# A change to a kernel

A Trainium2 kernel in Tile. Each change is traced through the code before it is run; then its result is given, and at the end why.

## The reference

~~~python
import math
import jax, jax.numpy as jnp
from jax import lax
import numpy as np
D_MODEL = 1024
BATCH = 1
SEQ = 2048
DEPTH = 1
D_CONV = 512
CONV_K = 3
N_HEADS = 8
HEAD_DIM = 64
D_ATTN = N_HEADS * HEAD_DIM
N_IDX_HEADS = 8
IDX_DIM = 64
TOPK_MAX = 256
Q_BLOCK = 128
N_BUCKETS = 32
MAX_EXACT = 16
MAX_DISTANCE = 128
D_FF = -(-8 * D_MODEL // (3 * 256)) * 256
EPS = 1e-6
PROJ_SIZES = (
    D_CONV, D_CONV, D_CONV,
    D_ATTN, HEAD_DIM, HEAD_DIM,
    N_IDX_HEADS * IDX_DIM, IDX_DIM,
    N_IDX_HEADS,
    D_MODEL, D_MODEL,
)
N_PROJ = int(sum(PROJ_SIZES))
PROJ_SPLITS = [int(v) for v in np.cumsum(PROJ_SIZES)[:-1]]
kernel_name = "hybrid_shortconv_dsa_gated_block"
def rms_norm(x, g):
    xf = x.astype(jnp.float32)
    y = xf * lax.rsqrt(jnp.mean(xf * xf, axis=-1, keepdims=True) + EPS)
    return (y * g.astype(jnp.float32)).astype(x.dtype)
def rel_bucket(dist):
    n = jnp.maximum(dist, 0)
    large = MAX_EXACT + (jnp.log(jnp.maximum(n, 1).astype(jnp.float32) / MAX_EXACT)
                         / math.log(MAX_DISTANCE / MAX_EXACT)
                         * (N_BUCKETS - MAX_EXACT)).astype(jnp.int32)
    large = jnp.minimum(large, N_BUCKETS - 1)
    return jnp.where(n < MAX_EXACT, n, large)
def short_conv_mixer(gate_b, gate_c, x_a, conv_w):
    u = gate_c * x_a
    rhs = conv_w[:, None, :].astype(u.dtype)
    y = lax.conv_general_dilated(u, rhs, window_strides=(1,), padding=[(CONV_K - 1, 0)],
                                 dimension_numbers=("NWC", "WIO", "NWC"),
                                 feature_group_count=D_CONV)
    return gate_b * y
def dsa_attention(q, k, v, iq, ik, iw, rel_bias):
    bsz, seq_len = q.shape[0], q.shape[1]
    k_top = min(TOPK_MAX, seq_len // 4)
    n_blk = seq_len // Q_BLOCK
    iw = iw * (N_IDX_HEADS ** -0.5 * IDX_DIM ** -0.5)
    s_pos = jnp.arange(seq_len, dtype=jnp.int32)
    t_blocks = s_pos.reshape(n_blk, Q_BLOCK)
    def to_blocks(a):
        return jnp.moveaxis(a.reshape(bsz, n_blk, Q_BLOCK, *a.shape[2:]), 1, 0)
    gather = jax.vmap(lambda arr, ind: arr[ind])
    def block_fn(args):
        q_b, iq_b, iw_b, t_b = args
        dots = jnp.einsum("bthd,bsd->bths", iq_b, ik)
        score = jnp.einsum("bth,bths->bts", iw_b, jax.nn.relu(dots)).astype(jnp.float32)
        causal = s_pos[None, :] <= t_b[:, None]
        score = jnp.where(causal[None], score, -jnp.inf)
        _, idx = lax.top_k(score, k_top)
        valid = idx <= t_b[None, :, None]
        k_sel = gather(k, idx)
        v_sel = gather(v, idx)
        logits = jnp.einsum("bthd,btkd->bhtk", q_b, k_sel).astype(jnp.float32) * (HEAD_DIM ** -0.5)
        bias = rel_bias[rel_bucket(t_b[None, :, None] - idx)]
        logits = logits + jnp.moveaxis(bias, -1, 1).astype(jnp.float32)
        logits = jnp.where(valid[:, None], logits, -jnp.inf)
        p = jax.nn.softmax(logits, axis=-1).astype(v.dtype)
        o = jnp.einsum("bhtk,btkd->bthd", p, v_sel)
        return o.reshape(bsz, Q_BLOCK, D_ATTN)
    out = lax.map(block_fn, (to_blocks(q), to_blocks(iq), to_blocks(iw), t_blocks))
    return jnp.moveaxis(out, 0, 1).reshape(bsz, seq_len, D_ATTN)
def setup_inputs(seed: int = 0) -> dict:
    key = jax.random.key(seed)
    ks = jax.random.split(key, 16)
    f32 = jnp.float32
    nrm = lambda k, shape, scale: jax.random.normal(k, shape, f32) * scale
    return {
        "x": nrm(ks[0], (BATCH, SEQ, D_MODEL), 1.0),
        "g_mix": 1.0 + nrm(ks[1], (DEPTH, D_MODEL), 0.02),
        "w_in": nrm(ks[2], (DEPTH, D_MODEL, N_PROJ), D_MODEL ** -0.5),
        "b_gate": nrm(ks[3], (DEPTH, 2 * D_MODEL), 0.02),
        "conv_w": nrm(ks[4], (DEPTH, CONV_K, D_CONV), CONV_K ** -0.5),
        "w_branch_a": nrm(ks[5], (DEPTH, D_CONV, D_MODEL), D_CONV ** -0.5),
        "w_branch_b": nrm(ks[6], (DEPTH, D_ATTN, D_MODEL), D_ATTN ** -0.5),
        "w_out": nrm(ks[7], (DEPTH, D_MODEL, D_MODEL), D_MODEL ** -0.5),
        "rel_bias": nrm(ks[8], (N_BUCKETS, N_HEADS), 0.5),
        "g_ffn": 1.0 + nrm(ks[9], (DEPTH, D_MODEL), 0.02),
        "w_ffn_gate": nrm(ks[10], (DEPTH, D_MODEL, D_FF), D_MODEL ** -0.5),
        "w_ffn_up": nrm(ks[11], (DEPTH, D_MODEL, D_FF), D_MODEL ** -0.5),
        "w_ffn_down": nrm(ks[12], (DEPTH, D_FF, D_MODEL), D_FF ** -0.5),
        "g_final": 1.0 + nrm(ks[13], (D_MODEL,), 0.02),
    }
def reference(x, g_mix, w_in, b_gate, conv_w, w_branch_a, w_branch_b, w_out, rel_bias,
              g_ffn, w_ffn_gate, w_ffn_up, w_ffn_down, g_final):
    bsz, seq_len, _ = x.shape
    for layer in range(DEPTH):
        h = rms_norm(x, g_mix[layer])
        proj = h @ w_in[layer]
        (c_b, c_c, c_x, q, k, v, iq, ik, iw, g_a, g_b) = jnp.split(proj, PROJ_SPLITS, axis=-1)
        y_a = short_conv_mixer(c_b, c_c, c_x, conv_w[layer]) @ w_branch_a[layer]
        attn = dsa_attention(q.reshape(bsz, seq_len, N_HEADS, HEAD_DIM), k, v,
                             iq.reshape(bsz, seq_len, N_IDX_HEADS, IDX_DIM), ik, iw, rel_bias)
        y_b = attn @ w_branch_b[layer]
        gates = jax.nn.sigmoid(jnp.concatenate([g_a, g_b], axis=-1) + b_gate[layer])
        merged = gates[..., :D_MODEL] * y_a + gates[..., D_MODEL:] * y_b
        x = x + merged @ w_out[layer]
        h2 = rms_norm(x, g_ffn[layer])
        x = x + (jax.nn.silu(h2 @ w_ffn_gate[layer]) * (h2 @ w_ffn_up[layer])) @ w_ffn_down[layer]
    return rms_norm(x, g_final)
_drawn_inputs = setup_inputs
def setup_inputs(seed=0):
    import zlib
    import numpy as np
    out = dict(_drawn_inputs(seed))
    spreads = {}
    factors = {'b_gate': 8.0, 'rel_bias': 3.096, 'g_ffn': 4.255, 'g_final': 2.743}
    for name, (base, spread) in spreads.items():
        noise = np.random.default_rng([zlib.crc32(name.encode()), seed]).standard_normal(out[name].shape)
        drawn = base * np.exp(spread * noise) if base else spread * noise
        out[name] = __import__('jax').numpy.asarray(drawn.astype(out[name].dtype))
    for name, factor in factors.items():
        out[name] = (out[name] * factor).astype(out[name].dtype)
    return out
~~~

## The kernel

This version passes the check below. Parts that the changes do not touch are left out, as marked.

~~~python
import math
from contextlib import ExitStack
import numpy as np
import concourse.bass as bass
import concourse.tile as tile
from concourse import mybir
from concourse.masks import make_identity
F32 = mybir.dt.float32
F32R = mybir.dt.float32r
BF16 = mybir.dt.bfloat16
F16 = mybir.dt.float16
I32 = mybir.dt.int32
U8 = mybir.dt.uint8
I8 = mybir.dt.int8
AF = mybir.ActivationFunctionType
ALU = mybir.AluOpType
PSUM = bass.MemoryType.PSUM
DRAM = bass.MemoryType.DRAM
P = 128
L = 2048
D = 1024
KT = D // P
NB = L // P
CH = 512
NC = L // CH
NH = 8
# ... lines 27 to 29 left out
NEG = -1e30
EPS = 1e-6
# ... lines 32 to 40 stand in the diff
    out, s = [], 0
    for i in range(parts):
        w = (blocks - s + (parts - i) - 1) // (parts - i)
        out.append((s * P, w * P))
        s += w
    return out
def trunk_kernel(tc, x, g_mix, w_in, b_gate, conv_w, w_a, w_b, w_out, rel_bias,
# ... lines 48 to 50 left out
    const = root.enter_context(tc.tile_pool(name="const", bufs=1))
    dram = root.enter_context(tc.tile_pool(name="dram", bufs=1, space=DRAM))
    def pool(stack, name, bufs=1, **kw):
        return stack.enter_context(tc.tile_pool(name=name, bufs=bufs, reuse_waits="tile", **kw))
    IQ = [dram.tile([NH, P, CH], F32R, name=f"IQ{c}") for c in range(NC)]
    QS = [dram.tile([NH, P, CH], F32R, name=f"QS{c}") for c in range(NC)]
    KS = [dram.tile([2, P, CH], F32R, name=f"KS{c}") for c in range(NC)]
    VS = [dram.tile([4, P, P], F32R, name=f"VS{c}") for c in range(NC)]
    YT = [dram.tile([512, CH], F32, name=f"YT{c}") for c in range(NC)]
# ... lines 60 to 65 stand in the diff
    ones = const.tile([P, 64], F32, name="ones")
    nc.gpsimd.memset(ones, 1.0)
    nhalf = const.tile([P, 1], F32, name="nhalf")
    nc.gpsimd.memset(nhalf, -0.5)
    cmin = const.tile([P, P], F32, name="cmin")
    nc.gpsimd.memset(cmin, 3e38)
    nc.gpsimd.affine_select(out=cmin, in_=cmin, compare_op=ALU.is_ge, fill=-3e38, base=0,
                            pattern=[[-1, P]], channel_multiplier=1)
    cadd = const.tile([P, 2 * P], BF16, name="cadd")
# ... lines 75 to 77 left out
    vecT = const.tile([P, 28], F32, name="vecT")
    bg = const.tile([P, 16], F32, name="bg")
    sbound = const.tile([P, NB], F32, name="sbound")
    for b in range(NB):
        nc.gpsimd.memset(sbound[:, b:b + 1], 0.5 - (2 * TOPK - (b + 1) * P))
# ... lines 83 to 88 stand in the diff
    def split_w(hi, lo, raw, lo_eng):
        nc.scalar.activation(hi, raw, AF.Copy)
        lo_eng.tensor_tensor(lo, raw, hi.bitcast(F32), op=ALU.subtract)
    def rms_h(xt, h, gB, small, sq):
        ss = small.tile([P, 1], F32, name="ss", tag="ss", bufs=3)
        nc.scalar.activation(sq, xt, AF.Square, accum_out=ss)
        ms = small.tile([P, 1], F32, name="ms", tag="ms", bufs=3)
        nc.gpsimd.tensor_scalar(ms, ss, 1.0 / D, EPS, op0=ALU.mult, op1=ALU.add)
        rs = small.tile([P, 1], F32, name="rs", tag="rs", bufs=3)
        nc.gpsimd.tensor_tensor(rs, ms, nhalf, op=ALU.pow)
        nc.vector.scalar_tensor_tensor(h, xt, rs, gB, op0=ALU.mult, op1=ALU.mult)
    def transpose_h(h, hi, lo, pool_, tag, o):
        for kk in range(0, KT, 4):
            tp = pool_.tile([P, CH], F32, name=tag, tag=tag)
            for j in range(4):
                nc.tensor.transpose(tp[:, j * P:(j + 1) * P], h[:, (kk + j) * P:(kk + j + 1) * P], ident)
            tv = tp.rearrange("p (k t) -> p k t", k=4)
            nc.scalar.activation(hi[:, kk:kk + 4, o:o + P], tv, AF.Copy)
            nc.vector.tensor_tensor(lo[:, kk:kk + 4, o:o + P], tv, hi[:, kk:kk + 4, o:o + P].bitcast(F32),
                                    op=ALU.subtract)
    def mm3(ps, whi, wlo, xhi, xlo, start, stop):
        nc.tensor.matmul(ps, whi, xhi, start=start, stop=False)
        nc.tensor.matmul(ps, whi, xlo, start=False, stop=False)
        nc.tensor.matmul(ps, wlo, xhi, start=False, stop=stop)
    a_stack = ExitStack()
    hTp = pool(a_stack, "hTp")
    hThi, hTlo = [], []
    for c in range(NC):
        hThi.append(hTp.tile([P, KT, CH], F32R, name=f"hThi{c}"))
        hTlo.append(hTp.tile([P, KT, CH], F32R, name=f"hTlo{c}"))
    IKH = hTp.tile([P, L], F32R, name="IKH")
    IKL = hTp.tile([P, L], F32R, name="IKL")
    small = pool(a_stack, "smallA")
    wp = pool(a_stack, "wpA")
    fp = pool(a_stack, "fpA")
    tk = pool(a_stack, "tk", side="right")
    mmp = pool(a_stack, "mmA", bufs=4, space=PSUM)
    scp = pool(a_stack, "scA", bufs=3, space=PSUM)
    tpp = pool(a_stack, "tpA", bufs=1, space=PSUM)
    def load_win(c0, m):
        hi, lo = [], []
        for k0 in range(0, KT, 4):
            raw = wp.tile([P, 4, P], F32, name="raw", tag="raw", bufs=2)
            nc.sync.dma_start(out=raw[:, :, 0:m],
                              in_=w_in[0, k0 * P:(k0 + 4) * P, c0:c0 + m].rearrange("(k p) m -> p k m", p=P))
            hi.append(wp.tile([P, 4, P], F32R, name="whi", tag="whi", bufs=3))
            lo.append(wp.tile([P, 4, P], F32R, name="wlo", tag="wlo", bufs=3))
# ... lines 136 to 142 stand in the diff
            for k in range(KT):
                mm3(ps[0:m], hi[k // 4][:, k % 4, 0:m], lo[k // 4][:, k % 4, 0:m], hThi[c][:, k, :], hTlo[c][:, k, :],
                    k == 0, k == KT - 1)
            evac(c, ps)
    def f2(shape=(P, CH), dtype=F32):
        return fp.tile(list(shape), dtype, name="f2", tag="f2", bufs=4)
# ... lines 149 to 153 left out
    def evac_ik(c, ps):
        cs = slice(c * CH, (c + 1) * CH)
# ... lines 156 to 158 left out
        tp = tpp.tile([P, CH], F32, name="tp", tag="tp")
# ... lines 160 to 174 left out
    def evac_kv(c, ps):
# ... lines 176 to 181 left out
        nc.scalar.copy(v[0:64], ps[64:128])
        tp = tpp.tile([P, CH], F32, name="tp", tag="tp")
        for j in range(4):
            nc.tensor.transpose(tp[:, j * 64:(j + 1) * 64], v[0:64, j * P:(j + 1) * P], ident[0:64, 0:64])
        vs = f2((P, 4, P), F32R)
        tv = tp[:, 0:256].rearrange("p (j d) -> p j d", d=64)
# ... lines 188 to 199 stand in the diff
                nc.tensor.matmul(sc[:, 0:w], iqb[:, h, :], IKL[:, s0:s0 + w], start=False, stop=True)
                r = tk.tile([P, CH], F32, name="r", tag="r", bufs=2)
# ... lines 202 to 219 stand in the diff
        neg = tiny("neg" + e, I32)
        nc.vector.tensor_scalar(neg, cnt, float(TOPK), -1.0, op0=ALU.is_lt, op1=ALU.mult)
        c = tiny("c" + e, I32)
        nc.vector.tensor_scalar(c, neg, 1 << 30, None, op0=ALU.bitwise_xor)
        for bit in range(30, 30 - bits, -1):
            cnt = count(ALU.is_ge, xs, c.bitcast(F32), n, e)
# ... lines 226 to 231 left out
    def refine(b, xs, n, c):
        e = "s"
# ... lines 234 to 246 stand in the diff
            nc.scalar.activation(g, sm, AF.Sign, bias=sbound[:, b:b + 1])
            if k < 23:
                n2 = tiny("nc", F32)
                nc.scalar.activation(n2, g, AF.Identity, scale=st[:, k:k + 1], bias=nc_)
# ... lines 251 to 254 left out
        nc.vector.scalar_tensor_tensor(up2, up, -1.0, nc_, op0=ALU.mult, op1=ALU.subtract)
        cnt = count(ALU.is_ge, xs, up2, n, e)
        dn = tiny("dn", F32)
        nc.vector.tensor_scalar(dn, cnt, float(TOPK), st[:, 22:23], op0=ALU.is_lt, op1=ALU.mult)
        r = tiny("res", F32)
# ... lines 260 to 266 stand in the diff
            thr = refine(b, S[:, 0:n], n, descend(S[:, 0:n], n, e, 8))
        else:
            thr = descend(S[:, 0:n], n, e, 31).bitcast(F32)
        cnt = count(ALU.is_gt, S[:, 0:n], thr, n, e)
        need = tiny("need" + e, F32)
        nc.vector.tensor_scalar(need, cnt, -1.0, float(TOPK), op0=ALU.mult, op1=ALU.add)
# ... lines 273 to 281 stand in the diff
            nc.vector.tensor_copy(prev, cs[:, w - 1:w])
            nc.vector.scalar_tensor_tensor(eq[:, 0:w], cs[:, 0:w], need, eq[:, 0:w], op0=ALU.is_le, op1=ALU.mult)
# ... lines 284 to 297 stand in the diff
        vecs = px.tile([28, P], F32, name="vecs")
        nc.sync.dma_start(out=vecs[0:16], in_=b_gate[0].rearrange("(r c) -> r c", c=P))
        nc.sync.dma_start(out=vecs[16:28], in_=conv_w[0].rearrange("j (r c) -> (j r) c", c=P))
        vp = tpp.tile([P, CH], F32, name="tp", tag="tp")
# ... lines 302 to 307 stand in the diff
                nc.sync.dma_start(out=xt, in_=x[0, i * P:(i + 1) * P, :])
                sq = px.tile([P, D], U8, name="sq", tag="sq", bufs=1)
                rms_h(xt, xt, gB, small, sq)
                transpose_h(xt, hThi[c], hTlo[c], scp, "sc", i % 4 * P)
            proj(C_IK, 72, evac_ik, (c,))
# ... lines 313 to 323 stand in the diff
            nc.scalar.activation(g, ps, AF.Tanh, bias=bg[:, j:j + 1], scale=0.5)
            nc.sync.dma_start(out=GT[c][j * P:(j + 1) * P, :], in_=g)
        return evac
    def conv_tile(ch):
# ... lines 328 to 334 stand in the diff
                nc.scalar.copy(U[:, o:o + CH], ps)
            def evac_x(c, ps):
                o = 2 + c % 2 * CH
                nc.vector.tensor_tensor(U[:, o:o + CH], ps, U[:, o:o + CH], op=ALU.mult)
            def evac_b(c, ps):
                y = f2()
# ... lines 341 to 345 left out
                nc.vector.tensor_tensor(y, ps, y, op=ALU.mult)
                nc.sync.dma_start(out=YT[c][ch * P:(ch + 1) * P, :], in_=y)
            cks = (2 * half, 2 * half + 1)
            proj(C_C + ch * P, P, evac_c, cks)
            proj(C_X + ch * P, P, evac_x, cks)
            if half == 0:
# ... lines 352 to 515 stand in the diff
                nc.gpsimd.tensor_tensor(ta, ta, tb, op=ALU.add)
                split_w(mg[i][0][:, j, :], mg[i][1][:, j, :], ta, nc.gpsimd)
        for tt in range(8):
            xt = x2p.tile([P, D], F32, name="x2", tag="x2", bufs=8)
# ... lines 520 to 570 stand in the diff
                ghi, glo = col_tile(w_g, f)
                uhi, ulo = col_tile(w_u, f)
                for i in range(2):
                    g = gup.tile([P, CH], F32, name="gu", tag="gu")
                    for k in range(KT):
                        mm3(g, ghi[:, k, :], glo[:, k, :], hT[i][0][:, k, :], hT[i][1][:, k, :], k == 0, k == KT - 1)
                    u = gup.tile([P, CH], F32, name="gu", tag="gu")
# ... lines 578 to 584 left out
                raw = raw4()
# ... lines 586 to 590 left out
            for tt in range(8):
                i, o = divmod(tt * P, CH)
                for n in range(2):
                    ns = slice(n * CH, (n + 1) * CH)
                    ps = dnp.tile([P, CH], F32, name="dn", tag="dn")
                    for e in range(2):
# ... lines 597 to 603 stand in the diff
            h = raw4()
            rms_h(x2[tt], h, gF, small, h)
# ... lines 606 to 612 stand in the diff
    large = 16 + (np.log(np.maximum(n, 1).astype(np.float32) / np.float32(16)) / np.float32(math.log(8.0))
                  * np.float32(16)).astype(np.int32)
    bucket = np.where(n < 16, n, np.minimum(large, NBUCKETS - 1))
    sel = np.zeros((NBUCKETS, 384), np.float32)
# ... lines 617 to 622 left out
def kernel(**inputs):
# ... lines 624 to 627 left out
    for name in _INS + ["bucket_selector"]:
        a = _bucket_selector() if name == "bucket_selector" else np.ascontiguousarray(inputs[name])
        arrays[f"in_{name}_dram"] = a
        args.append(nc.dram_tensor(f"in_{name}_dram", a.shape, mybir.dt.from_np(a.dtype), kind="ExternalInput").ap())
    args.append(nc.dram_tensor("out_0_dram", (1, L, D), F32, kind="ExternalOutput").ap())
# ... lines 633 to 636 left out
~~~

## The check

Each version is built for the chip and then run in the instruction-level simulator with its race detector on. The run must end, and the outputs must be finite and agree with the reference within bounds. A version can fail by a data race, a semaphore race, a deadlock, NaN or inf, wrong values, a read of memory that it has not written, or a refusal by the build. The simulator fills memory that was never written with NaN and refuses most reads of bytes that still belong to an earlier tile. Tile gives a tile its slot at its first write; tiles of one tag take their slots in the order in which the code first writes them, while other ready work may be reordered; a deadlock over slots is found when the kernel is built. The race detector takes semaphore waits and drains, with what follows from them, as order. Queue order serves between TensorE's matmuls and transposes, except in the row-tile case below; on another engine it does not order a compute instruction's write after an earlier compute instruction's read, whatever the distance. It also counts as data races, when nothing orders them, two engines on one PSUM bank and 32-partition quadrant, reads included; two matmuls from different row tiles of one tiling mode into one bank and quadrant; and two Pool instructions in which different Q7 cores both read or both write the same 16 partitions, the cores being counted from each operand's start partition. A wait on an engine's compute instruction covers its earlier compute instructions. Most reads of SBUF or PSUM bytes last written under another tensor's name are refused, padding included.

## Change 1, to the kernel above

~~~diff
--- before.py
+++ after.py
@@ -32,9 +32,6 @@
 C_B, C_C, C_X, C_Q, C_K, C_IQ, C_IK, C_GA = 0, 512, 1024, 1536, 2048, 2176, 2688, 2760
 NBUCKETS = 32
 LOW = 1 << 20
-def _mark(nc, label):
-    MARKS.append((int(nc.get_next_instruction_name().split("-")[1]), label))
-MARKS = []
 def cut(n):
     blocks = n // P
     parts = -(-blocks // 4)
@@ -60,6 +57,7 @@
     AT = [dram.tile([512, CH], F32, name=f"AT{c}") for c in range(NC)]
     GT = [dram.tile([2 * D, CH], F32, name=f"GT{c}") for c in range(NC)]
     MS = [dram.tile([P, (b + 1) * P], BF16, name=f"MS{b}") for b in range(NB)]
+    SD = [dram.tile([P, (b + 1) * P], F32, name=f"SD{b}") for b in range(NB)]
     BS = dram.tile([P, NH, 384], F32, name="BS")
     ident = const.tile([P, P], F32, name="ident")
     make_identity(nc, ident)
@@ -83,6 +81,10 @@
     pows = const.tile([P, 24], F32, name="pows")
     for k in range(24):
         nc.gpsimd.memset(pows[:, k:k + 1], -(2.0 ** -(k + 1)))
+    zero = const.tile([P, 1], F32, name="zero")
+    nc.gpsimd.memset(zero, 0.0)
+    zerob = const.tile([P, 1], BF16, name="zerob")
+    nc.gpsimd.memset(zerob, 0.0)
     iwT = const.tile([P, NB, NH], F32, name="iwT")
     def bcast(ap):
         return bass.AP(ap.tensor, ap.offset, [[0, P], [1, D]])
@@ -136,7 +138,6 @@
             split_w(hi[-1][:, :, 0:m], lo[-1][:, :, 0:m], raw[:, :, 0:m], nc.gpsimd)
         return hi, lo
     def proj(c0, m, evac, chunks=range(NC)):
-        _mark(nc, f'proj{c0}')
         hi, lo = load_win(c0, m)
         for c in chunks:
             ps = mmp.tile([P, CH], F32, name="mm", tag="mm")
@@ -188,12 +189,12 @@
         nc.scalar.activation(vs[:, :, 0:64], tv, AF.Copy)
         nc.vector.tensor_tensor(vs[:, :, 64:128], tv, vs[:, :, 0:64].bitcast(F32), op=ALU.subtract)
         nc.sync.dma_start(out=VS[c].rearrange("j p d -> p j d").bitcast(F32), in_=vs.bitcast(F32))
-    def score(b, S):
-        _mark(nc, f'score{b}')
-        iqb = fp.tile([P, NH, P], F32R, name="iqb", tag="iqb", bufs=1)
+    def score(b):
+        iqb = fp.tile([P, NH, P], F32R, name="iqb", tag="iqu", bufs=1)
         c, o = divmod(b * P, CH)
         nc.gpsimd.dma_start(out=iqb, in_=IQ[c][:, :, o:o + P].rearrange("h p t -> p h t"))
         for s0, w in cut((b + 1) * P):
+            acc = tk.tile([P, CH], F32, name="acc", tag="acc", bufs=2)
             for h in range(NH):
                 sc = scp.tile([P, CH], F32, name="sc", tag="sc")
                 nc.tensor.matmul(sc[:, 0:w], iqb[:, h, :], IKH[:, s0:s0 + w], start=True, stop=False)
@@ -202,18 +203,21 @@
                 nc.scalar.activation(r[:, 0:w], sc[:, 0:w], AF.Relu)
                 wv = iwT[:, b, h:h + 1]
                 if h == 0:
-                    nc.vector.tensor_scalar(S[:, s0:s0 + w], r[:, 0:w], wv, None, op0=ALU.mult)
+                    nc.vector.tensor_scalar(acc[:, 0:w], r[:, 0:w], wv, None, op0=ALU.mult)
                 else:
-                    nc.vector.scalar_tensor_tensor(S[:, s0:s0 + w], r[:, 0:w], wv, S[:, s0:s0 + w],
+                    nc.vector.scalar_tensor_tensor(acc[:, 0:w], r[:, 0:w], wv, acc[:, 0:w],
                                                    op0=ALU.mult, op1=ALU.add)
-        d = S[:, b * P:(b + 1) * P]
-        nc.vector.tensor_tensor(d, d, cmin, op=ALU.min)
+            if s0 + w == (b + 1) * P:
+                nc.vector.tensor_tensor(acc[:, w - P:w], acc[:, w - P:w], cmin, op=ALU.min)
+            nc.sync.dma_start(out=SD[b][:, s0:s0 + w], in_=acc[:, 0:w])
+    TK = {"p": tk, "len": 8 * P}
     def tiny(name, dtype, bufs=2):
-        return tk.tile([P, 1], dtype, name=name, tag="t_" + name, bufs=bufs)
+        return TK["p"].tile([P, 1], dtype, name=name, tag="t_" + name, bufs=bufs)
     def count(op, xs, thr, n, e):
-        junk = (tk if e == "v" else tkb).tile([P, L], I8, name="junk" + e, tag="junk" + e, bufs=1)
+        junk = TK["p"].tile([P, TK["len"]], I8, name="junk" + e, tag="junk" + e, bufs=1)
         cnt = tiny("cnt" + e, F32)
-        nc.vector.tensor_scalar(junk[:, 0:n], xs, thr, None, op0=op, op1=ALU.add, accum_out=cnt)
+        nc.vector.scalar_tensor_tensor(junk[:, 0:n], xs, thr, zerob.broadcast_to([P, n]), op0=op, op1=ALU.bypass,
+                                       accum_out=cnt)
         return cnt
     def descend(xs, n, e, bits):
         cnt = count(ALU.is_ge, xs, 0.0, n, e)
@@ -234,13 +238,13 @@
         E = tiny("E", I32, 1)
         nc.vector.tensor_scalar(E, c, 0x7F800000, None, op0=ALU.bitwise_and)
         E = E.bitcast(F32)
-        st = tk.tile([P, 24], F32, name="st", tag="st", bufs=1)
+        st = TK["p"].tile([P, 24], F32, name="st", tag="st", bufs=1)
         nc.vector.tensor_scalar(E, E, 2.0 ** -126, None, op0=ALU.max)
         nc.vector.tensor_scalar(st, pows, E, None, op0=ALU.mult)
         nc_ = tiny("nc", F32)
         nc.vector.tensor_scalar(nc_, c.bitcast(F32), -1.0, None, op0=ALU.mult)
         for k in range(1, 24):
-            sg = tkb.tile([P, L], I8, name="junks", tag="junks", bufs=1)
+            sg = TK["p"].tile([P, TK["len"]], I8, name="junks", tag="junks", bufs=1)
             sm = tiny("sm", F32)
             nc.scalar.activation(sg[:, 0:n], xs, AF.Sign, bias=nc_, accum_out=sm)
             g = tiny("g", F32)
@@ -260,7 +264,6 @@
         nc.vector.tensor_tensor(r, up2, dn, op=ALU.add)
         return r
     def topk(b, S, sign_engine):
-        _mark(nc, f'topk{b}')
         n = (b + 1) * P
         e = "s" if sign_engine else "v"
         if sign_engine:
@@ -273,9 +276,9 @@
         prev = 0.0
         for s0, w in cut(n):
             sl = S[:, s0:s0 + w]
-            eq = tk.tile([P, CH], BF16, name="eq", tag="eq", bufs=1)
-            cs = tk.tile([P, CH], F16, name="cs", tag="cs", bufs=1)
-            mk = tk.tile([P, CH], BF16, name="mk", tag="mk", bufs=1)
+            eq = TK["p"].tile([P, CH], BF16, name="eq", tag="eq", bufs=1)
+            cs = TK["p"].tile([P, CH], F16, name="cs", tag="cs", bufs=1)
+            mk = TK["p"].tile([P, CH], BF16, name="mk", tag="mk", bufs=1)
             nc.vector.tensor_scalar(eq[:, 0:w], sl, thr, None, op0=ALU.is_equal)
             nc.vector.tensor_tensor_scan(cs[:, 0:w], eq[:, 0:w], eq[:, 0:w], prev, ALU.add, ALU.bypass)
             prev = tiny("last" + e, F32)
@@ -284,14 +287,12 @@
             nc.vector.scalar_tensor_tensor(eq[:, 0:w], sl, thr, eq[:, 0:w], op0=ALU.is_gt, op1=ALU.add)
             nc.scalar.activation(mk[:, 0:w], eq[:, 0:w], AF.Copy, scale=-NEG, bias=NEG)
             nc.sync.dma_start(out=MS[b][:, s0:s0 + w], in_=mk[:, 0:w])
-    def index_block(b):
-        if b % 2:
-            S = tk.tile([P, L], F32, name="SA", tag="SA", bufs=1)
-        else:
-            S = tkb.tile([P, 15 * P], F32, name="SB", tag="SB", bufs=1)
-        score(b, S)
+    def select_block(b, sign_engine):
         with tc.high_priority(offset=-LOW):
-            topk(b, S, b % 2 == 0)
+            tag = "SB" if sign_engine else "SA"
+            S = TK["p"].tile([P, TK["len"]], F32, name=tag, tag=tag, bufs=1)
+            nc.sync.dma_start(out=S[:, 0:(b + 1) * P], in_=SD[b])
+            topk(b, S, sign_engine)
     with tc.tile_pool(name="px", bufs=1, side="right") as px:
         gB = px.tile([P, D], F32, name="gB")
         nc.sync.dma_start(out=gB, in_=bcast(g_mix[0]))
@@ -302,6 +303,18 @@
         nc.tensor.transpose(vp[:, 0:28], vecs, ident[0:28, 0:28])
         nc.vector.tensor_copy(vecT, vp[:, 0:28])
         nc.vector.tensor_scalar(bg, vp[:, 0:16], 0.5, None, op0=ALU.mult)
+        rbt = px.tile([NBUCKETS, NH], F32, name="rbt")
+        nc.sync.dma_start(out=rbt, in_=rel_bias)
+        oht = px.tile([NBUCKETS, 384], F32, name="oht")
+        nc.sync.dma_start(out=oht, in_=onehot)
+        rbb = fp.tile([NBUCKETS, NH, P], F32, name="rbb", tag="iqu", bufs=1)
+        nc.vector.tensor_copy(rbb, rbt[:, :, None].broadcast_to([NBUCKETS, NH, P]))
+        for h in range(NH):
+            bp = mmp.tile([P, CH], F32, name="mm", tag="mm")
+            nc.tensor.matmul(bp[:, 0:384], rbb[:, h, :], oht, start=True, stop=True)
+            bsb = f2()
+            nc.scalar.copy(bsb[:, 0:384], bp[:, 0:384])
+            nc.sync.dma_start(out=BS[:, h, :], in_=bsb[:, 0:384])
         for c in range(NC):
             for i in range(4 * c, 4 * c + 4):
                 xt = px.tile([P, D], F32, name="xt", tag="xt", bufs=2)
@@ -313,11 +326,14 @@
             for j in range(4):
                 proj(C_IQ + j * P, P, evac_heads(j, IQ, 1.0), (c,))
             proj(C_K, P, evac_kv, (c,))
-    tkb = pool(a_stack, "tkb", side="right")
-    for b in range(2, NB):
-        index_block(b)
+    for b in range(2, 6):
+        score(b)
+        select_block(b, False)
     for j in range(4):
         proj(C_Q + j * P, P, evac_heads(j, QS, 0.125))
+        score(6 + j)
+        if j < 2:
+            select_block(6 + j, False)
     def evac_gate(j):
         def evac(c, ps):
             g = f2()
@@ -328,7 +344,7 @@
         carry = small.tile([P, 2], F32, name="carry", tag="carry", bufs=2)
         nc.gpsimd.memset(carry, 0.0)
         for half in range(2):
-            U = tkb.tile([P, 2 + 2 * CH], F32, name="U", tag="U", bufs=1)
+            U = fp.tile([P, 2 + 2 * CH], F32, name="U", tag="iqu", bufs=1)
             nc.vector.tensor_copy(U[:, 0:2], carry)
             def evac_c(c, ps):
                 o = 2 + c % 2 * CH
@@ -352,164 +368,161 @@
                 carry = small.tile([P, 2], F32, name="carry", tag="carry", bufs=2)
                 nc.vector.tensor_copy(carry, U[:, 2 * CH:2 * CH + 2])
             proj(C_B + ch * P, P, evac_b, cks)
+    for j in range(6):
+        proj(C_GA + j * P, P, evac_gate(j))
+        score(10 + j)
     for ch in range(4):
         conv_tile(ch)
-        for j in range(4 * ch, 4 * ch + 4):
-            proj(C_GA + j * P, P, evac_gate(j))
+    for j in range(6, 16):
+        proj(C_GA + j * P, P, evac_gate(j))
     a_stack.close()
-    b_stack = ExitStack()
-    _mark(nc, 'B0')
-    kvp = pool(b_stack, "kvB")
-    ap = pool(b_stack, "apB")
-    lgp = pool(b_stack, "lgB", bufs=2, space=PSUM)
-    tpb = pool(b_stack, "tpB", bufs=2, space=PSUM)
-    pvp = pool(b_stack, "pvB", bufs=1, space=PSUM)
-    rp = pool(b_stack, "rB", bufs=1, space=PSUM)
-    biasT = kvp.tile([P, NH, 256], F32, name="biasT")
-    zero = kvp.tile([P, 1], F32, name="zero")
-    nc.gpsimd.memset(zero, 0.0)
-    KH = kvp.tile([P, L], F32R, name="KH")
-    KL = kvp.tile([P, L], F32R, name="KL")
-    V = kvp.tile([P, NB, P], F32R, name="V")
-    rbt = kvp.tile([NBUCKETS, NH], F32, name="rbt")
-    nc.sync.dma_start(out=rbt, in_=rel_bias)
-    oht = kvp.tile([NBUCKETS, 384], F32, name="oht")
-    nc.sync.dma_start(out=oht, in_=onehot)
-    rbb = ap.tile([NBUCKETS, NH, P], F32, name="rbb", tag="q", bufs=2)
-    nc.vector.tensor_copy(rbb, rbt[:, :, None].broadcast_to([NBUCKETS, NH, P]))
-    for h in range(NH):
-        bp = lgp.tile([P, 2 * CH], F32, name="lg", tag="lg")
-        nc.tensor.matmul(bp[:, 0:384], rbb[:, h, :], oht, start=True, stop=True)
-        bsb = ap.tile([P, 2 * CH], F32, name="MB", tag="MB", bufs=4)
-        nc.scalar.copy(bsb[:, 0:384], bp[:, 0:384])
-        nc.sync.dma_start(out=BS[:, h, :], in_=bsb[:, 0:384])
-    bsr = BS[:]
-    nc.sync.dma_start(out=biasT,
-                      in_=bass.AP(bsr.tensor, bsr.offset + 127, [[NH * 384 - 1, P], [384, NH], [1, 256]]))
-    for c in range(NC):
-        nc.gpsimd.dma_start(out=KH[:, c * CH:(c + 1) * CH], in_=KS[c][0])
-        nc.gpsimd.dma_start(out=KL[:, c * CH:(c + 1) * CH], in_=KS[c][1])
-        nc.gpsimd.dma_start(out=V[:, 4 * c:4 * c + 4, :], in_=VS[c].rearrange("j p d -> p j d"))
-    def attend(b):
-        _mark(nc, f'attend{b}')
-        n = (b + 1) * P
-        c, o = divmod(b * P, CH)
-        q = ap.tile([P, NH, P], F32R, name="q", tag="q", bufs=2)
-        nc.gpsimd.dma_start(out=q, in_=QS[c][:, :, o:o + P].rearrange("h p t -> p h t"))
-        if b < 2:
-            Mt = cadd[:, 2 * P - n:]
-        else:
-            Mt = ap.tile([P, L], BF16, name="Mt", tag="Mt", bufs=2)
-            nc.sync.dma_start(out=Mt[:, 0:n], in_=MS[b])
-        cuts = [0] + list(range(CH if 0 < n % (2 * CH) < 2 * P < n else 2 * CH, n, 2 * CH)) + [n]
-        spans = [(s0, s1 - s0) for s0, s1 in zip(cuts, cuts[1:])]
-        lw = spans[-1][1]
-        near = min(lw, 2 * P)
-        far = lw - near
-        MBs = [ap.tile([P, 2 * CH], F32, name="MB", tag="MB", bufs=4) for _ in range(2)]
-        if far:
-            for MB in MBs:
-                nc.gpsimd.tensor_tensor(MB[:, 0:far], Mt[:, n - lw:n - near], zero.broadcast_to([P, far]), op=ALU.add)
-        for hg in range(2):
-            Ps = []
-            sums = ap.tile([P, 4], F32, name="sums", tag="sums", bufs=3)
-            for hh in range(4):
-                h = 4 * hg + hh
-                MB = MBs[h % 2]
-                nc.gpsimd.tensor_tensor(MB[:, far:lw], Mt[:, n - near:n], biasT[:, h, 2 * P - near:], op=ALU.add)
-                pr = ap.tile([P, L], F32, name="pr", tag="pr", bufs=9)
-                mx = ap.tile([P, 2], F32, name="mx", tag="mx", bufs=6)
-                for i, (s0, w) in enumerate(spans):
-                    lg = lgp.tile([P, 2 * CH], F32, name="lg", tag="lg")
-                    for o2 in range(0, w, CH):
-                        e2 = min(o2 + CH, w)
-                        nc.tensor.matmul(lg[:, o2:e2], q[:, h, :], KH[:, s0 + o2:s0 + e2], start=True, stop=False)
-                        nc.tensor.matmul(lg[:, o2:e2], q[:, h, :], KL[:, s0 + o2:s0 + e2], start=False, stop=True)
-                    m = MB[:, 0:w] if i == len(spans) - 1 else Mt[:, s0:s0 + w]
-                    nc.vector.tensor_tensor_reduce(pr[:, s0:s0 + w], lg[:, 0:w], m, 1.0, -3e38, ALU.add, ALU.max,
-                                                   mx[:, i:i + 1])
-                nm = ap.tile([P, 3], F32, name="nm", tag="nm", bufs=6)
-                nc.vector.tensor_scalar(nm[:, 0:len(spans)], mx[:, 0:len(spans)], -1.0, None, op0=ALU.mult,
-                                        op1=ALU.min, accum_out=nm[:, 2:3])
-                nc.scalar.activation(pr[:, 0:n], pr[:, 0:n], AF.Exp, bias=nm[:, 2:3], accum_out=sums[:, hh:hh + 1])
-                Ps.append(pr)
-            rec = ap.tile([P, 4], F32, name="rec", tag="rec", bufs=3)
-            nc.vector.reciprocal(rec, sums)
-            diag = ap.tile([P, 4, P], F32, name="diag", tag="diag", bufs=2)
-            nc.gpsimd.tensor_tensor(diag, ident[:, None, :].broadcast_to([P, 4, P]),
-                                    rec[:, :, None].broadcast_to([P, 4, P]), op=ALU.mult)
-            R = rp.tile([P, CH], F32, name="R", tag="R")
-            nc.tensor.matmul(R[0:64], ones, diag.rearrange("p h t -> p (h t)"), start=True, stop=True)
-            pv = pvp.tile([P, CH], F32, name="pv", tag="pv")
-            for sb in range(b + 1):
-                tp = tpb.tile([P, CH], F32, name="tpb", tag="tpb")
+    tkc = ExitStack()
+    TK["p"], TK["len"] = pool(tkc, "tkc", side="right"), L
+    for b in (8, 11, 12, 15):
+        select_block(b, False)
+    for b in (9, 10, 13, 14):
+        select_block(b, True)
+    def attention(half):
+        b_stack = ExitStack()
+        LH = (half + 1) * 1024
+        kvp = pool(b_stack, f"kv{half}")
+        ap = pool(b_stack, f"ap{half}")
+        lgp = pool(b_stack, f"lg{half}", bufs=2, space=PSUM)
+        tpb = pool(b_stack, f"tpb{half}", bufs=3, space=PSUM)
+        pvp = pool(b_stack, f"pv{half}", bufs=1, space=PSUM)
+        biasT = kvp.tile([P, NH, 256], F32, name="biasT")
+        KH = kvp.tile([P, LH], F32R, name="KH")
+        KL = kvp.tile([P, LH], F32R, name="KL")
+        V = kvp.tile([P, LH // P, P], F32R, name="V")
+        for c in range(LH // CH):
+            nc.gpsimd.dma_start(out=KH[:, c * CH:(c + 1) * CH], in_=KS[c][0])
+            nc.gpsimd.dma_start(out=KL[:, c * CH:(c + 1) * CH], in_=KS[c][1])
+            nc.gpsimd.dma_start(out=V[:, 4 * c:4 * c + 4, :], in_=VS[c].rearrange("j p d -> p j d"))
+        bsr = BS[:]
+        nc.sync.dma_start(out=biasT,
+                          in_=bass.AP(bsr.tensor, bsr.offset + 127, [[NH * 384 - 1, P], [384, NH], [1, 256]]))
+        def attend(b):
+            n = (b + 1) * P
+            c, o = divmod(b * P, CH)
+            q = ap.tile([P, NH, P], F32R, name="q", tag="q", bufs=2)
+            nc.gpsimd.dma_start(out=q, in_=QS[c][:, :, o:o + P].rearrange("h p t -> p h t"))
+            if b < 2:
+                Mt = cadd[:, 2 * P - n:]
+            else:
+                Mt = ap.tile([P, LH], BF16, name="Mt", tag="Mt", bufs=2)
+                nc.sync.dma_start(out=Mt[:, 0:n], in_=MS[b])
+            cuts = [0] + list(range(CH if 0 < n % (2 * CH) < 2 * P < n else 2 * CH, n, 2 * CH)) + [n]
+            spans = [(s0, s1 - s0) for s0, s1 in zip(cuts, cuts[1:])]
+            lw = spans[-1][1]
+            near = min(lw, 2 * P)
+            far = lw - near
+            MBs = [ap.tile([P, 2 * CH], F32, name="MB", tag="MB", bufs=4) for _ in range(2)]
+            if far:
+                for MB in MBs:
+                    nc.gpsimd.tensor_tensor(MB[:, 0:far], Mt[:, n - lw:n - near], zero.broadcast_to([P, far]), op=ALU.add)
+            for hg in range(2):
+                Ps = []
+                sums = ap.tile([P, 4], F32, name="sums", tag="sums", bufs=3)
                 for hh in range(4):
-                    nc.tensor.transpose(tp[:, hh * P:(hh + 1) * P], Ps[hh][:, sb * P:(sb + 1) * P], ident)
-                ph = ap.tile([P, CH], F32R, name="ph", tag="ph", bufs=3)
-                pl = ap.tile([P, CH], F32R, name="pl", tag="pl", bufs=3)
-                nc.scalar.activation(ph, tp, AF.Copy)
-                nc.vector.tensor_tensor(pl, tp, ph.bitcast(F32), op=ALU.subtract)
-                nc.tensor.matmul(pv, V[:, sb, :], ph, start=sb == 0, stop=False)
-                nc.tensor.matmul(pv, V[:, sb, :], pl, start=False, stop=sb == b)
-            t1 = ap.tile([64, CH], F32, name="t1", tag="t1", bufs=2)
-            nc.scalar.copy(t1, pv[64:128])
-            t2 = ap.tile([64, CH], F32, name="t2", tag="t2", bufs=2)
-            nc.scalar.copy(t2, pv[0:64])
-            nc.gpsimd.tensor_tensor(t2, t2, t1, op=ALU.add)
-            nc.vector.tensor_tensor(t2, R[0:64], t2, op=ALU.mult)
-            nc.sync.dma_start(out=AT[c].rearrange("(h d) t -> d h t", d=64)[:, 4 * hg:4 * hg + 4, o:o + P],
-                              in_=t2.rearrange("d (h t) -> d h t", h=4))
-    for b in range(NB):
-        attend(b)
-    b_stack.close()
-    mc = ExitStack()
-    small = pool(mc, "smallC")
-    x2p = pool(mc, "x2p")
-    bigp = pool(mc, "bigp", bufs=4)
-    gup = pool(mc, "gup", bufs=4, space=PSUM)
-    dnp = pool(mc, "dnp", bufs=3, space=PSUM)
-    tpc = pool(mc, "tpc", bufs=1, space=PSUM)
-    def big_tile(name):
-        return bigp.tile([P, KT, CH], F32R, name=name, tag="big")
+                    h = 4 * hg + hh
+                    MB = MBs[h % 2]
+                    nc.gpsimd.tensor_tensor(MB[:, far:lw], Mt[:, n - near:n], biasT[:, h, 2 * P - near:], op=ALU.add)
+                    pr = ap.tile([P, LH], F32, name="pr", tag="pr", bufs=9)
+                    mx = ap.tile([P, 2], F32, name="mx", tag="mx", bufs=6)
+                    for i, (s0, w) in enumerate(spans):
+                        lg = lgp.tile([P, 2 * CH], F32, name="lg", tag="lg")
+                        for o2 in range(0, w, CH):
+                            e2 = min(o2 + CH, w)
+                            nc.tensor.matmul(lg[:, o2:e2], q[:, h, :], KH[:, s0 + o2:s0 + e2], start=True, stop=False)
+                            nc.tensor.matmul(lg[:, o2:e2], q[:, h, :], KL[:, s0 + o2:s0 + e2], start=False, stop=True)
+                        m = MB[:, 0:w] if i == len(spans) - 1 else Mt[:, s0:s0 + w]
+                        nc.vector.tensor_tensor_reduce(pr[:, s0:s0 + w], lg[:, 0:w], m, 1.0, -3e38, ALU.add, ALU.max,
+                                                       mx[:, i:i + 1])
+                    nm = ap.tile([P, 3], F32, name="nm", tag="nm", bufs=6)
+                    nc.vector.tensor_scalar(nm[:, 0:len(spans)], mx[:, 0:len(spans)], -1.0, None, op0=ALU.mult,
+                                            op1=ALU.min, accum_out=nm[:, 2:3])
+                    nc.scalar.activation(pr[:, 0:n], pr[:, 0:n], AF.Exp, bias=nm[:, 2:3], accum_out=sums[:, hh:hh + 1])
+                    Ps.append(pr)
+                rec = ap.tile([P, 4], F32, name="rec", tag="rec", bufs=3)
+                nc.vector.reciprocal(rec, sums)
+                diag = ap.tile([P, 4, P], F32, name="diag", tag="diag", bufs=2)
+                nc.gpsimd.tensor_tensor(diag, ident[:, None, :].broadcast_to([P, 4, P]),
+                                        rec[:, :, None].broadcast_to([P, 4, P]), op=ALU.mult)
+                pv = pvp.tile([P, CH], F32, name="pv", tag="pv")
+                for sb in range(b + 1):
+                    tp = tpb.tile([P, CH], F32, name="tpb", tag="tpb")
+                    for hh in range(4):
+                        nc.tensor.transpose(tp[:, hh * P:(hh + 1) * P], Ps[hh][:, sb * P:(sb + 1) * P], ident)
+                    ph = ap.tile([P, CH], F32R, name="ph", tag="ph", bufs=4)
+                    pl = ap.tile([P, CH], F32R, name="pl", tag="pl", bufs=4)
+                    nc.scalar.activation(ph, tp, AF.Copy)
+                    nc.vector.tensor_tensor(pl, tp, ph.bitcast(F32), op=ALU.subtract)
+                    nc.tensor.matmul(pv, V[:, sb, :], ph, start=sb == 0, stop=False)
+                    nc.tensor.matmul(pv, V[:, sb, :], pl, start=False, stop=sb == b)
+                R = tpb.tile([P, CH], F32, name="tpb", tag="tpb")
+                nc.tensor.matmul(R[0:64], ones, diag.rearrange("p h t -> p (h t)"), start=True, stop=True)
+                t1 = ap.tile([64, CH], F32, name="t1", tag="t1", bufs=2)
+                nc.scalar.copy(t1, pv[64:128])
+                t2 = ap.tile([64, CH], F32, name="t2", tag="t2", bufs=2)
+                nc.scalar.copy(t2, pv[0:64])
+                nc.gpsimd.tensor_tensor(t2, t2, t1, op=ALU.add)
+                nc.vector.tensor_tensor(t2, R[0:64], t2, op=ALU.mult)
+                nc.sync.dma_start(out=AT[c].rearrange("(h d) t -> d h t", d=64)[:, 4 * hg:4 * hg + 4, o:o + P],
+                                  in_=t2.rearrange("d (h t) -> d h t", h=4))
+        for b in range(8 * half, 8 * half + 8):
+            attend(b)
+        b_stack.close()
     for half in (0, 1):
+        attention(half)
+        mc = ExitStack()
+        small = pool(mc, f"smallC{half}")
+        bigp = pool(mc, f"bigp{half}", bufs=4)
+        x2p = pool(mc, f"x2p{half}")
+        gup = pool(mc, f"gup{half}", bufs=4, space=PSUM)
+        dnp = pool(mc, f"dnp{half}", bufs=4, space=PSUM)
+        def big_tile(name):
+            return bigp.tile([P, KT, CH], F32R, name=name, tag="big")
         x2 = []
         chs = (2 * half, 2 * half + 1)
-        _mark(nc, f'M{half}')
         ms = ExitStack()
         mw = pool(ms, f"mw{half}")
         mi = pool(ms, f"mi{half}")
+        def raw4():
+            return mi.tile([P, 2, CH], F32, name="raw4", tag="raw4", bufs=2)
         yo = []
         for c in chs:
             four = []
             for src in (YT[c], AT[c]):
-                hi = mi.tile([P, 4, CH], F32R, name="y8", tag="y8", bufs=8)
-                lo = mi.tile([P, 4, CH], F32R, name="y8", tag="y8", bufs=8)
+                hi, lo = [], []
                 for k0 in (0, 2):
-                    raw = mi.tile([P, 2, CH], F32, name="raw4", tag="raw4", bufs=3)
+                    raw = raw4()
                     nc.sync.dma_start(out=raw, in_=src[k0 * P:(k0 + 2) * P, :].rearrange("(k p) t -> p k t", p=P))
-                    split_w(hi[:, k0:k0 + 2, :], lo[:, k0:k0 + 2, :], raw, nc.vector)
+                    for dst in (hi, lo):
+                        dst.append(x2p.tile([P, 2, CH], F32R, name="y4", tag="x2", bufs=8) if src is YT[c] else
+                                   mi.tile([P, 2, CH], F32R, name="o4", tag="o4", bufs=12))
+                    split_w(hi[-1], lo[-1], raw, nc.vector)
                 four += [hi, lo]
             yo.append(four)
         mg = [(big_tile("mghi"), big_tile("mglo")) for _ in chs]
         for j in range(KT):
             w4 = []
             for w in (w_a, w_b):
-                raw = mw.tile([P, 4, P], F32, name="raw2", tag="raw2", bufs=3)
+                raw = mw.tile([P, 4, P], F32, name="raw2", tag="raw2", bufs=2)
                 nc.sync.dma_start(out=raw, in_=w[0, :, j * P:(j + 1) * P].rearrange("(k p) m -> p k m", p=P))
-                hi = mw.tile([P, 4, P], F32R, name="wab", tag="wab", bufs=8)
-                lo = mw.tile([P, 4, P], F32R, name="wab", tag="wab", bufs=8)
+                hi = mw.tile([P, 4, P], F32R, name="wab", tag="wab", bufs=6)
+                lo = mw.tile([P, 4, P], F32R, name="wab", tag="wab", bufs=6)
                 split_w(hi, lo, raw, nc.gpsimd)
                 w4 += [hi, lo]
             for i, c in enumerate(chs):
                 ya = gup.tile([P, CH], F32, name="gu", tag="gu")
                 for k in range(4):
-                    mm3(ya, w4[0][:, k, :], w4[1][:, k, :], yo[i][0][:, k, :], yo[i][1][:, k, :], k == 0, k == 3)
+                    mm3(ya, w4[0][:, k, :], w4[1][:, k, :], yo[i][0][k // 2][:, k % 2, :], yo[i][1][k // 2][:, k % 2, :], k == 0, k == 3)
                 yb = gup.tile([P, CH], F32, name="gu", tag="gu")
                 for k in range(4):
-                    mm3(yb, w4[2][:, k, :], w4[3][:, k, :], yo[i][2][:, k, :], yo[i][3][:, k, :], k == 0, k == 3)
-                ta = mw.tile([P, CH], F32, name="ta", tag="ta", bufs=4)
+                    mm3(yb, w4[2][:, k, :], w4[3][:, k, :], yo[i][2][k // 2][:, k % 2, :], yo[i][3][k // 2][:, k % 2, :], k == 0, k == 3)
+                ta = mw.tile([P, CH], F32, name="ta", tag="ta", bufs=3)
                 nc.sync.dma_start(out=ta, in_=GT[c][j * P:(j + 1) * P, :])
-                tb = mw.tile([P, CH], F32, name="ta", tag="ta", bufs=4)
+                tb = mw.tile([P, CH], F32, name="ta", tag="ta", bufs=3)
                 nc.sync.dma_start(out=tb, in_=GT[c][D + j * P:D + (j + 1) * P, :])
                 nc.vector.scalar_tensor_tensor(ta, ta, 1.0, ya, op0=ALU.add, op1=ALU.mult)
                 nc.vector.scalar_tensor_tensor(tb, tb, 1.0, yb, op0=ALU.add, op1=ALU.mult)
@@ -520,51 +533,54 @@
             t0 = half * 1024 + tt * P
             nc.sync.dma_start(out=xt, in_=x[0, t0:t0 + P, :])
             x2.append(xt)
+        gB = mi.tile([P, D], F32, name="gB")
+        nc.sync.dma_start(out=gB, in_=bcast(g_ffn[0]))
+        hT = []
+        def norm_transpose(tt):
+            i, o = divmod(tt * P, CH)
+            if o == 0:
+                hT.append((big_tile("h2hi"), big_tile("h2lo")))
+            h = raw4().rearrange("p a b -> p (a b)")
+            rms_h(x2[tt], h, gB, small, h)
+            transpose_h(h, hT[i][0], hT[i][1], gup, "gu", o)
         for n in range(2):
             ns = slice(n * CH, (n + 1) * CH)
             wo = []
-            for k0 in (0, 4):
-                hi = mi.tile([P, 4, CH], F32R, name="y8", tag="y8", bufs=8)
-                lo = mi.tile([P, 4, CH], F32R, name="y8", tag="y8", bufs=8)
-                for kk in (0, 2):
-                    raw = mi.tile([P, 2, CH], F32, name="raw4", tag="raw4", bufs=3)
-                    r0 = (k0 + kk) * P
-                    nc.sync.dma_start(out=raw, in_=w_out[0, r0:r0 + 2 * P, ns].rearrange("(k p) m -> p k m", p=P))
-                    split_w(hi[:, kk:kk + 2, :], lo[:, kk:kk + 2, :], raw, nc.vector)
+            for k0 in range(0, KT, 2):
+                hi = mi.tile([P, 2, CH], F32R, name="o4", tag="o4", bufs=12)
+                lo = mi.tile([P, 2, CH], F32R, name="o4", tag="o4", bufs=12)
+                raw = raw4()
+                nc.sync.dma_start(out=raw, in_=w_out[0, k0 * P:(k0 + 2) * P, ns].rearrange("(k p) m -> p k m", p=P))
+                split_w(hi, lo, raw, nc.vector)
                 wo.append((hi, lo))
             for tt in range(8):
                 i, o = divmod(tt * P, CH)
                 ps = dnp.tile([P, CH], F32, name="dn", tag="dn")
                 for k in range(KT):
-                    whi, wlo = wo[k // 4]
-                    mm3(ps, mg[i][0][:, k, o:o + P], mg[i][1][:, k, o:o + P], whi[:, k % 4, :], wlo[:, k % 4, :],
+                    whi, wlo = wo[k // 2]
+                    mm3(ps, mg[i][0][:, k, o:o + P], mg[i][1][:, k, o:o + P], whi[:, k % 2, :], wlo[:, k % 2, :],
                         k == 0, k == KT - 1)
                 nc.vector.scalar_tensor_tensor(x2[tt][:, ns], ps, 0.5, x2[tt][:, ns], op0=ALU.mult, op1=ALU.add)
+                if n == 1 and tt >= 4:
+                    norm_transpose(tt - 4)
+        for tt in range(4, 8):
+            norm_transpose(tt)
         ms.close()
-        _mark(nc, f'C{half}')
         cs = ExitStack()
         cw = pool(cs, f"cw{half}")
         ci = pool(cs, f"ci{half}")
-        gB = cw.tile([P, D], F32, name="gBf")
-        nc.sync.dma_start(out=gB, in_=bcast(g_ffn[0]))
-        hT = [(big_tile("h2hi"), big_tile("h2lo")) for _ in chs]
         def raw4():
             return cw.tile([P, D], F32, name="raw4", tag="raw4", bufs=3)
-        for tt in range(8):
-            h = raw4()
-            rms_h(x2[tt], h, gB, small, h)
-            i, o = divmod(tt * P, CH)
-            transpose_h(h, hT[i][0], hT[i][1], tpc, "tp", o)
         def col_tile(w, f):
             raw = raw4().rearrange("p (k m) -> p k m", k=KT)
             nc.sync.dma_start(out=raw, in_=w[0, :, f * P:(f + 1) * P].rearrange("(k p) m -> p k m", p=P))
-            hi = cw.tile([P, KT, P], F32R, name="wgu", tag="wgu", bufs=7)
-            lo = cw.tile([P, KT, P], F32R, name="wgu", tag="wgu", bufs=7)
+            hi = cw.tile([P, KT, P], F32R, name="wgu", tag="wgu", bufs=6)
+            lo = cw.tile([P, KT, P], F32R, name="wgu", tag="wgu", bufs=6)
             split_w(hi, lo, raw, nc.gpsimd)
             return hi, lo
         for fpair in range(NF // 2):
-            hid = [(ci.tile([P, 2, CH], F32R, name="hid", tag="hid", bufs=6),
-                    ci.tile([P, 2, CH], F32R, name="hid", tag="hid", bufs=6)) for _ in chs]
+            hid = [(ci.tile([P, 2, CH], F32R, name="hid", tag="hid", bufs=4),
+                    ci.tile([P, 2, CH], F32R, name="hid", tag="hid", bufs=4)) for _ in chs]
             wd = []
             for e in range(2):
                 f = 2 * fpair + e
@@ -597,7 +613,6 @@
                         mm3(ps, hid[i][0][:, e, o:o + P], hid[i][1][:, e, o:o + P], wd[e][0][:, ns], wd[e][1][:, ns],
                             e == 0, e == 1)
                     nc.vector.scalar_tensor_tensor(x2[tt][:, ns], ps, 0.5, x2[tt][:, ns], op0=ALU.mult, op1=ALU.add)
-        _mark(nc, f'F{half}')
         gF = raw4()
         nc.sync.dma_start(out=gF, in_=bcast(g_final))
         for tt in range(8):
@@ -606,7 +621,9 @@
             t0 = half * 1024 + tt * P
             nc.sync.dma_start(out=out[0, t0:t0 + P, :], in_=h)
         cs.close()
-    mc.close()
+        mc.close()
+        if half == 0:
+            tkc.close()
     root.close()
 def _bucket_selector():
     n = np.arange(384)
~~~

### Trace

**Step 1. The hunks in order.**
- `_mark` and `MARKS` go, with every printed call.
- DRAM tiles `SD[b]` appear, `[P,(b+1)*P]` F32. `zero` (F32) and `zerob` (BF16) go into `const`.
- `score(b)` accumulates in `acc` (pool `tk`, 2 buffers) and stores to `SD[b]`. `iqb` takes tag `iqu`.
- `tiny`, `count`, `refine` and `topk` allocate from `TK["p"]`, `junk` and `sg` with length `TK["len"]`. `count` becomes `scalar_tensor_tensor`.
- `select_block` reloads S from `SD`. Bias table work moves into the `px` scope, and the order of score and select changes.
- `U` moves to tag `iqu`. Pool `tkb` goes and `tkc` is opened after `a_stack.close()`.
- Attention is split by half. R shares tag `tpb` (3 buffers).
- Merge: `y4` shares tag `x2`, `o4` has 12 buffers, and fewer `wab`, `ta`, `wgu` and `hid` remain. `norm_transpose` runs inside the `w_out` loop on `gup` banks, and `tpc` goes.

**Step 2. Removed names.** `tkb` was used by `junk`, `sg`, `SB` and `U`, and all four are rewritten. `tpc` had one printed user, now `gup`. Left-out lines might name `MARKS`, but nothing printed does.

**Step 3. Are all blocks scored and selected once?** Scores run 2–5, then `6 + j` gives 6–9, then `10 + j` gives 10–15. Selects run 2–5, 6 and 7 from `tk`, then 8, 11, 12, 15 and 9, 10, 13, 14 from `tkc`. That is 2..15 exactly. In `tk`, `len` is 1024 and the largest n is 8*128 = 1024, so it holds.

**Step 4. Score pieces.** For b=2, `cut(384)` gives (0,384). The piece ends at 384, so `acc[:, 256:384]` gets `cmin`. For b=8, n=1152 is 9 blocks in 3 parts of 384, and only the last meets `s0 + w == 1152`. For b=15 there are four pieces of 512. Together the pieces cover columns 0 to n, and `S[:, 0:(b+1)*P]` is loaded from the same `SD[b]`, which Tile orders as a read after writes. All later reads of S stop at n. No unwritten byte is read.

**Step 5. The new `count`.** It is `scalar_tensor_tensor(junk, xs, thr, zerob.broadcast_to([P, n]), op0, op1=bypass, accum_out=cnt)`. `thr` is an fp32 immediate or a [P,1] fp32 pointer. Both tensor inputs are in SBUF and start at partition 0, so the quadrant hazard does not arise. The accumulator is F32. Does the accumulator sum here? For `tensor_scalar` the reduction was named by `op1=ALU.add`. In this form op1 is the elementwise second operation, and bypass should pass the comparison through. The Trainium skill does not say which reduction this form uses; a sum is the natural one. If it copied op1 instead, counts would be wrong. This stays as residual risk. `zerob` is memset before any use.

**Step 6. Space in phase A.**
- The old peak was with `tkb`: SB 7680 + junks 2048 + U 4128 = 13856. The new peak is with `px`: 13824 + `rbt` 32 + `oht` 1536 = 15392, which is +1536.
- `tk`: SA −4096, junkv −1024, acc +4096, so −1024. `iqu` grows from 4096 to 4128, +32. `const` is +64. The sum is +608.
- `tk` no longer holds the sign tags: `st` 96, six `s` tags at 64 each for 384, `E` 32, and nc, sm, g, up, dn, res for 384. That is −896.
- The net is −288 bytes against a version that fit.

**Step 7. Space in the merge, with `tkc` alive.**
- `bigp` 65536, `x2p` 32768, `mi` 8192 + 49152 + 4096 = 61440, `mw` 4096 + 12288 + 6144 = 22528, `small` 288, `const` about 2752. The sum is 185312.
- `tkc`: S tiles 16384, junk 4096, eq/cs/mk 3072, st 96, tiny about 1200, so 24848.
- The total is about 210160, against about 208 KiB. By the same count the old phase A needed about 211700 and was accepted.
- For the FFN, the printed pools are 12 KiB of `raw4`, 24 of `wgu`, 16 of `hid`, plus 96 for `bigp` and `x2p`. The left-out lines, the `wd` tags among them, prevent an exact sum, but about 33 KiB remains for them beside `tkc`.
- Attention half 1: 32 KiB for `kv`, 132 KiB for `ap`. That fits.

**Step 8. PSUM banks.** A has 4+3+1. Attention has 2×2 for `lg`, 3 for `tpb` and 1 for `pv`, so 8. The merge has 4+4. All equal eight.

**Step 9. Tag `iqu`, one buffer.** Writers in code order are `rbb`, the `iqb`s, then the `U`s. `rbb` is dead after eight matmuls. Each `iqb` dies inside `score`. Scores stand between complete `proj` calls and all precede `conv_tile`. No holder waits for a later tile of the tag.

**Step 10. `bigp` with four buffers.** `mg` fills all four. `h2hi` and `h2lo` of the first pair are created by `norm_transpose(0)`, called at n=1, tt=4. The last read of `mg[0]` is n=1, tt=3, so two slots can be freed first. The second pair is created by `norm_transpose(4)` after the loop, when `mg[1]` was last read at tt=7. Does tt=0 have a final `x2` by then? Its n=1 update preceded it. No cycle.

**Step 11. `x2` and `o4`.** `y4` makes 2 chunks × 2 `k0` × 2 = 8 tiles in eight slots. The eight `xt` loads come after j=7, where the `y4` readers end. `o4` holds 8 from AT. The n=0 weights take 4 free slots, then 4 released ones. The n=1 weights take 4 free ones and wait for the other 4 on n=0's matmuls, which need only `dn` banks. `k // 2` and `k % 2` match the two-row tiles, for k=3 tile 1 row 1, for k=7 tile 3 row 1.

**Step 12. `raw4`, `wab`, `ta`, `hid`.** `raw4` has 2 buffers, and every raw dies at its split and every h at its transposes. The name `raw4` is rebound only after the last `norm_transpose`. `wab` needs 4 of 6, `ta` 2 of 3, `hid` exactly 4. They serialize without a ring.

**Step 13. `tkc` order.** `eq`, `cs` and `mk` are shared with one buffer, so block 9's `eq` comes after block 15's. Block 15 needs `SD[15]` and the slots that blocks 8, 11 and 12 release, so it finishes. Attention half 0 needs MS 2–7 from `tk` only. `tkc.close()` follows `mc.close()`, and later tiles there wait on releases. The selects need no data and no slot from attention.

**Step 14. Attention.** At b=7, n=1024: one span, matmuls in two 512 pieces, columns within LH=1024. At b=8, n=1152: cuts [0,512,1152]. At b=15: two spans of 1024. V has LH/128 blocks, filled by `4 * c`. R is written after the last transpose, in its own bank, and Vector reads R as its only PSUM input. `BS` is written once in the `px` scope and read by each half.

**Step 15. Weighing.** No race, cycle or unwritten read was found. The riskiest new access is the early `hT` write into `bigp`, closed by `if n == 1 and tt >= 4`. The remaining doubts are the accumulator form in `count`, which would show as wrong values, and the tight space. The forecast is a pass.

Verdict before the run: it passes the check (chance of passing: 82 in 100).

### Result

The version passed the check.

## Why change 1 passed

A near version produced NaN or inf:

~~~text
NonfiniteError: SD6_110 has 114688 nan elements, 100%
~~~

From that version to this one:

~~~diff
--- before.py
+++ after.py
@@ -33,7 +33,4 @@
 NBUCKETS = 32
 LOW = 1 << 20
-def _mark(nc, label):
-    MARKS.append((int(nc.get_next_instruction_name().split("-")[1]), label))
-MARKS = []
 def cut(n):
     blocks = n // P
@@ -142,5 +139,4 @@
         return hi, lo
     def proj(c0, m, evac, chunks=range(NC)):
-        _mark(nc, f'proj{c0}')
         hi, lo = load_win(c0, m)
         for c in chunks:
@@ -195,5 +191,4 @@
         nc.sync.dma_start(out=VS[c].rearrange("j p d -> p j d").bitcast(F32), in_=vs.bitcast(F32))
     def score(b):
-        _mark(nc, f'score{b}')
         iqb = fp.tile([P, NH, P], F32R, name="iqb", tag="iqu", bufs=1)
         c, o = divmod(b * P, CH)
@@ -270,5 +265,4 @@
         return r
     def topk(b, S, sign_engine):
-        _mark(nc, f'topk{b}')
         n = (b + 1) * P
         e = "s" if sign_engine else "v"
@@ -335,9 +329,10 @@
     for b in range(2, 6):
         score(b)
-    for b in range(2, 8):
         select_block(b, False)
     for j in range(4):
         proj(C_Q + j * P, P, evac_heads(j, QS, 0.125))
         score(6 + j)
+        if j < 2:
+            select_block(6 + j, False)
     def evac_gate(j):
         def evac(c, ps):
@@ -389,5 +384,4 @@
         select_block(b, True)
     def attention(half):
-        _mark(nc, f'B{half}')
         b_stack = ExitStack()
         LH = (half + 1) * 1024
@@ -409,5 +403,4 @@
                           in_=bass.AP(bsr.tensor, bsr.offset + 127, [[NH * 384 - 1, P], [384, NH], [1, 256]]))
         def attend(b):
-            _mark(nc, f'attend{b}')
             n = (b + 1) * P
             c, o = divmod(b * P, CH)
@@ -492,5 +485,4 @@
         x2 = []
         chs = (2 * half, 2 * half + 1)
-        _mark(nc, f'M{half}')
         ms = ExitStack()
         mw = pool(ms, f"mw{half}")
@@ -575,5 +567,4 @@
             norm_transpose(tt)
         ms.close()
-        _mark(nc, f'C{half}')
         cs = ExitStack()
         cw = pool(cs, f"cw{half}")
@@ -623,5 +614,4 @@
                             e == 0, e == 1)
                     nc.vector.scalar_tensor_tensor(x2[tt][:, ns], ps, 0.5, x2[tt][:, ns], op0=ALU.mult, op1=ALU.add)
-        _mark(nc, f'F{half}')
         gF = raw4()
         nc.sync.dma_start(out=gF, in_=bcast(g_final))
~~~

The easiest place to break is the new DRAM round trip. `score(b)` writes `SD[b]` through `nc.sync.dma_start(out=SD[b][:, s0:s0 + w], in_=acc[:, 0:w])`, and `select_block(b, ...)` loads `SD[b]` into S. Tile derives the dependency from the order in which the code issues the accesses, so a load issued before its writer has nothing to wait for.

The near version ran `for b in range(2, 8)` over `select_block(b, False)` when only blocks 2 to 5 had been scored. `select_block(6, False)` thus loaded `SD[6]` before `score(6)`. The message fits: `SD6_110` has 114688 NaN elements, 100%, and `SD[6]` holds 128 × 7 × 128 = 114688, none of them written. Block 7 had the same fault by the code, but the message names only the first.

This version scores and selects 2 to 5 in pairs, then issues `score(6 + j)` before `if j < 2: select_block(6 + j, False)`. Blocks 8 to 15 are selected after `a_stack.close()`, when `score(10 + j)` has reached 15. The negative offset in `tc.high_priority(offset=-LOW)` changes priority only and supplies no missing writer. The deciding rule comes from the code and the check's NaN fill, confirmed by the message.

On a chip. No chip run of this version is shown, and a pass in the simulator leaves that open.

The trace in hindsight. Steps 3 and 4 carry the decision: 3 lists the scores and selects, 4 shows that the pieces cover columns 0 to n. Neither compares the issue order of `score(6)` and `select_block(6, False)`. Step 4's "which Tile orders as a read after writes" takes the writer's earlier place for granted, which is the very point where the near version failed.

The pass settles the doubt in step 5, as far as the simulator goes: the accumulator form in `count` gives usable counts. It also settles the fit of about 210160 bytes in step 7, whose comparison figure of 211700 rested on left-out lines, as did its remainder for the FFN.

To carry over. When a buffer handed directly from producer to consumer becomes a DRAM round trip and the calls are regrouped into loops, check for each index that the writing call is issued before the reading one, besides checking that both index sets match.
